# A change to a kernel

A Trainium2 kernel in raw Bass. Each change is traced through the code before it is run; then its result is given, and at the end why.

## The inputs

From the reference program:

~~~python
D_MODEL = 1024
BATCH = 1
SEQ = 256
DEPTH = 2
CHUNK = 64
Q_BLOCK = 128
EPS = 1e-6
A_HEADS = 8
A_HEAD_DIM = 64
A_WIDTH = A_HEADS * A_HEAD_DIM
KV_LATENT = 128
IDX_HEADS = 8
IDX_DIM = 64
TOPK_MAX = 256
B_WIDTH = D_MODEL - A_WIDTH
B_GROUPS = 4
B_GROUP_DIM = B_WIDTH // B_GROUPS
SGU_CHUNK = 128
POOL_WINDOWS = (2, 4, 8, 16)
C_GROUPS = len(POOL_WINDOWS)
C_GROUP_DIM = D_MODEL // C_GROUPS
N_GROUPS = 4
EXPERTS_PER_GROUP = 8
N_EXPERTS = N_GROUPS * EXPERTS_PER_GROUP
TOP_K_IN_GROUP = 2
D_EXPERT = 256
IN_SIZES = (A_WIDTH, KV_LATENT, IDX_HEADS * IDX_DIM, IDX_DIM, IDX_HEADS, B_WIDTH, B_WIDTH)
D_IN = sum(IN_SIZES)
IN_OFFSETS = tuple(int(o) for o in np.cumsum(IN_SIZES)[:-1])
N_EVEN = (DEPTH + 1) // 2
N_ODD = DEPTH // 2
kernel_name = "hybrid_dsa_sgu_pool_hmoe_trunk"
_drawn_inputs = setup_inputs
def setup_inputs(seed: int = 0) -> dict:
    key = jax.random.key(seed)
    ks = iter(jax.random.split(key, 32))
    f32 = jnp.float32
    D = D_MODEL
    def nrm(shape, scale):
        return jax.random.normal(next(ks), shape, f32) * scale
    def gain(shape):
        return 1.0 + 0.02 * jax.random.normal(next(ks), shape, f32)
    return {
        "x": nrm((BATCH, SEQ, D), 1.0),
        "c": nrm((BATCH, D), 1.0),
        "w_mod": nrm((DEPTH, D, 6 * D), 0.5 * D ** -0.5),
        "b_mod": nrm((DEPTH, 6 * D), 0.02),
        "norm_mix": gain((DEPTH, D)),
        "norm_ffn": gain((DEPTH, D)),
        "w_in": nrm((N_EVEN, D, D_IN), D ** -0.5),
        "kv_norm": gain((N_EVEN, KV_LATENT)),
        "w_kv_up": nrm((N_EVEN, KV_LATENT, 2 * A_HEAD_DIM), KV_LATENT ** -0.5),
        "sgu_norm": gain((N_EVEN, B_WIDTH)),
        "w_s": nrm((N_EVEN, B_GROUPS, SGU_CHUNK, SGU_CHUNK), SGU_CHUNK ** -0.5),
        "b_s": gain((N_EVEN, B_GROUPS, SGU_CHUNK)),
        "w_o": nrm((N_EVEN, D, D), D ** -0.5),
        "w_pool": nrm((N_ODD, C_GROUPS, C_GROUP_DIM, C_GROUP_DIM), C_GROUP_DIM ** -0.5),
        "pool_scale": gain((N_ODD, D)),
        "w_gr": nrm((DEPTH, D, N_GROUPS), D ** -0.5),
        "b_gr": nrm((DEPTH, N_GROUPS), 0.01),
        "w_er": nrm((DEPTH, D, N_EXPERTS), D ** -0.5),
        "b_er": nrm((DEPTH, N_EXPERTS), 0.01),
        "w_gate": nrm((DEPTH, N_EXPERTS, D, D_EXPERT), D ** -0.5),
        "w_up": nrm((DEPTH, N_EXPERTS, D, D_EXPERT), D ** -0.5),
        "w_down": nrm((DEPTH, N_EXPERTS, D_EXPERT, D), D_EXPERT ** -0.5),
        "norm_out": gain((D,)),
    }
def setup_inputs(seed=0):
    import zlib
    import numpy as np
    out = dict(_drawn_inputs(seed))
    spreads = {}
    factors = {'norm_mix': 3.066,
     'norm_ffn': 4.151,
     'kv_norm': 8.0,
     'sgu_norm': 8.0,
     'b_s': 7.337,
     'pool_scale': 5.902,
     'b_gr': 5.43,
     'b_er': 6.461,
     'norm_out': 2.812}
    for name, (base, spread) in spreads.items():
        noise = np.random.default_rng([zlib.crc32(name.encode()), seed]).standard_normal(out[name].shape)
        drawn = base * np.exp(spread * noise) if base else spread * noise
        out[name] = __import__('jax').numpy.asarray(drawn.astype(out[name].dtype))
    for name, factor in factors.items():
        out[name] = (out[name] * factor).astype(out[name].dtype)
    return out
~~~

## The kernel

This version passes the check below. Parts that the changes do not touch are left out, as marked.

~~~python
from contextlib import ExitStack
import concourse.bass as bass
from concourse import mybir
F32 = mybir.dt.float32
F32R = mybir.dt.float32r
I32 = mybir.dt.int32
ALU = mybir.AluOpType
ACT = mybir.ActivationFunctionType
AX = mybir.AxisListType.X
P = 128
EPS = 1e-6
CHUNK = 64
# ... lines 13 to 16 left out
def trunk(nc, x, c, w_mod, b_mod, norm_mix, norm_ffn, w_in, kv_norm, w_kv_up, sgu_norm, w_s, b_s, w_o,
          w_pool, pool_scale, w_gr, b_gr, w_er, b_er, w_gate, w_up, w_down, norm_out, out):
    T, D = x.shape[1:]
    L, NE, _, FE = w_gate.shape
    NG = w_gr.shape[2]
    EG = NE // NG
    TT, KT, FT = T // P, D // P, FE // P
    H, HD = 8, 64
    LAT = kv_norm.shape[1]
    HALF = 512
    SLOTS = 2 * T
    WIN = 64
    PASSES = T // WIN
    PADDED = SLOTS + WIN
# ... lines 31 to 33 left out
    RCOLS = EG + NE
    assert (T, D, L, NE, FE, NG, LAT, BW) == (256, 1024, 2, 32, 256, 4, 128, 512)
    with ExitStack() as ctx:
# ... lines 37 to 40 left out
        CH = 4
        XS = 4
        EDGE, REACH = 16, P + 16
        ring = sb("ring", [P, CH * KT * HALF])
        dn_w = sb("dn_w", [P, 2, FT, D])
        with nc.sbuf_tensor("early_w", [P, KT * HALF], F32) as early_w:
            pass
        xn_parts = sb("xn_parts", [P, 2, TT, D], F32R)
        sel = sb("sel", [P, TT, SLOTS], F32R)
        x_res = sb("x_res", [P, TT, D])
        xn = sb("xn", [P, TT, D])
        hT = sb("hT", [P, KT, T])
        gates = sb("gates", [P, 4, D])
# ... lines 54 to 56 left out
        before = sb("before", [P, P])
        slot_no = sb("slot_no", [P, SLOTS])
        rows = sb("rows", [P, D])
        wroute_room = sb("wroute", [P, L * KT * RCOLS + HD - RCOLS])
        join = sb("join", [P, RCOLS])
        broute = sb("broute", [P, L, RCOLS])
# ... lines 63 to 68 left out
        ab = sb("ab", [P, L, 4, KT])
        cs = sb("cs", [P, 3, KT])
# ... lines 71 to 82 left out
        win_i = sb("win_i", [1, PASSES * NE + 2], I32)
        eid_i = sb("eid_i", [1, PASSES * NE], I32)
        grp_i = sb("grp_i", [1, L], I32)
        ring_w = ring[:, :].rearrange("p (s w m) -> p s w m", s=CH, w=2)
        ring_k = ring[:, :].rearrange("p (s w k f) -> p s w k f", s=CH, w=2, k=KT)
        wroute = wroute_room[:, 0:L * KT * RCOLS].rearrange("p (l k n) -> p l k n", l=L, k=KT)
# ... lines 89 to 104 left out
        ws_raw = ar(3072, 512, g=4)
        score, keep, dist = ar(8192, 512, t=2), ar(8704, 512, t=2), ar(9216, 512, t=2)
        bsb, wsT = ar(9728, 512, g=4), ar(10240, 512, g=4)
        kiT, kT, v2 = ar(10752, 256), ar(11008, 256), ar(11264, 256, t=2)
        xnf = xn[:, :, :].rearrange("p a b -> p (a b)")
        catT = xnf.rearrange("p (k t) -> p k t", k=8)
# ... lines 111 to 116 stand in the diff
        th, gl = hflat[:, 0:FE], hflat[:, FE:2 * FE]
        act_s = hflat[:, 1024:1280].rearrange("p (t f) -> p t f", t=FT)
        actT = [v.rearrange("p (t s) -> p t s", t=FT) for v in (hflat[:, 1280:1536], ar(6656, 256))]
        raw_lg = (stage[:, 1, :], stage[:, 0, :])
        gate_a, gate_b, hot = hflat[:, 512:768], hflat[:, 768:1024], hflat[:, 1536:1792]
        pos_now, slot_gate = hflat[:, 1792:1793], hflat[:, 1793:1795]
# ... lines 123 to 127 left out
        asg1, asg2, asg, tot = v3(270, NE), v3(334, NE), v3(398, NE), rt[:, 526:526 + P]
        bank = [ctx.enter_context(nc.psum_tensor(f"bank{i}", [P, 512], F32)) for i in range(8)]
        mods = [(l, v) for l in range(L) for v in range(6)]
        def halves(vec):
            return [("mod", 2 * mods.index(vec) + part) for part in range(2)]
# ... lines 133 to 135 left out
        ATT, EARLY_W, ARENA_A, ARENA_B = CH, CH + 1, CH + 2, CH + 3
        second_down = [(xn[:, :, :], gates[:, 2 - l:4 - l, :]) for l in range(L)]
        last_down = [[v.rearrange("p t d -> p (t d)").rearrange("p (e t m) -> p e t m", e=2, t=FT) for v in rooms] for rooms in second_down]
        front = [(("mod", 0), 0), (("mod", 1), 1), (("mod", 2), 2), (("mod", 3), 3), (("in", "kv"), ATT), (("in", "qi"), EARLY_W),
                 (m2a, 0), (m2b, 1), (n0a, 2), (("in", "q"), ATT), (("in", "v"), 3), (n0b, 0), (("in", "u"), 1),
                 (("out", 0), EARLY_W), (m4a, 2), (m4b, 0), (("out", 1), 3), (m3a, 2), (m3b, 0), (m5a, 1), (n4b, 2), (m5b, ATT),
                 (n1a, ARENA_A), (n1b, ARENA_B), (n4a, ATT)]
        middle = [(m, slot) for m, slot in zip(halves((1, 2)) + halves((1, 3)) + halves((1, 5)), (0, 1, 3, 2, 0, 1))]
        plan, slots = zip(*front, *middle)
        FIRST = len(front)
        PAIRS = (((0, 2), (1, 3)), ((2, 3), (0, 1)))
        place = {key: n for n, key in enumerate(plan)}
        by_dve = [m2a, m2b, m4b, m3a, m3b, n4b, m5a, m5b]
        by_pe = [("mod", 0), ("mod", 1), ("mod", 2), ("mod", 3), ("in", "kv"), ("in", "qi"), n0a, ("in", "q"), n0b, ("in", "v"), m4a, ("in", "u"),
# ... lines 150 to 155 stand in the diff
        def slot_freed(eng, n):
            past = [plan[i] for i in range(n) if slot_of(i) == slot_of(n)]
            if not past:
                return
            key = past[-1]
            if key in by_dve:
                eng.wait_ge(S["dve_used"], by_dve.index(key) + 1)
            else:
                eng.wait_ge(S["chunk_done"], chunk_no[key] + 1)
        def slot_at(n):
            where = slot_of(n)
            if where in (ARENA_A, ARENA_B):
                return ar((where - ARENA_A) * KT * HALF, KT * HALF)
            return scratch if where == ATT else early_w if where == EARLY_W else ring[:, where * KT * HALF:(where + 1) * KT * HALF]
        def chunk_at(n):
            return slot_at(n).rearrange("p (k n) -> p k n", k=KT)
        def mod_at(n):
            return slot_at(n).rearrange("p (k n) -> p k n", k=KT // 2)
        def arrivals(n):
            return 16 * sum(chunk_dmas[i] for i in range(n + 1) if slot_of(i) == slot_of(n))
# ... lines 176 to 186 left out
        vec_sum[0, 4], vec_sum[0, 3], vec_sum[1, 4] = gates[:, 3, :], gates[:, 2, :], ar(8192, D)
# ... lines 188 to 201 left out
            columns_past = [v for v in past if v not in GATE and (vec in GATE or banks_of(v) == banks_of(vec))]
            if columns_past and columns.index(columns_past[-1]) < 2:
                eng.wait_ge(S["col_turned"], columns.index(columns_past[-1]) + 1)
            elif columns_past:
                eng.wait_ge(S["col_kept"], columns.index(columns_past[-1]) - 1)
# ... lines 207 to 213 stand in the diff
            att_done att_shift att_exp att_ready p_turned pT_ready pv_done cat_act ln_bias
            mix_done sgu_done sgu_kept bT_ready
            lg_done g_shift e_group e_pair_in e_pair asg_ready tot_done tot_ready off_done
            slot_ready sel_ready rows_turned rows_act rows_dve xg_done xg_act xg_dve xw_half win_ready
            row_done row_kept band_ready x_scaled out_dve out_stored scale_ready dve_own pool_own""".split()
        S = {n: sem(n) for n in names}
        chunk_in = [sem(f"chunk_in{i}") for i in range(CH + 4)]
        second_in = (chunk_in[EARLY_W], chunk_in[ATT])
        second_past = (arrivals(place["out", 0]), arrivals(place[n4a]))
        gate_in = [[sem(f"gate_in{l}_{i}") for i in range(2)] for l in range(L)]
        up_in = [[sem(f"up_in{l}_{i}") for i in range(2)] for l in range(L)]
        dn_in = [sem(f"dn_in{l}") for l in range(L)]
        last_in = [(second_in[l], up_in[l][0]) for l in range(L)]
        E = [{n: sem(f"{n}{l}") for n in ("xw_ready", "gate_done", "unit_done", "gu_tanh", "gl_ready", "act_ready", "act_turned",
                                          "actT_ready", "down_done", "y_kept", "y_hi", "y_lo", "places_step", "sel_kept",
                                          "slot_gate", "comb_done")} for l in range(L)]
        POOLED = (2, 3, 6, 7)
        def gather_bank(k):
            return bank[1 if k == 4 else 2 + k % 4]
        def head_at(place):
            return 2 * (place % (H // 2)) + place // (H // 2)
# ... lines 235 to 237 left out
            return PAIRS[l][b]
        def of_pair(view, l, b):
            first, second = pair_slots(l, b)
            return view[:, first:second + 1:second - first]
        EARLY, SMALL, LATE = 5, 3, 5 + 4 * L
# ... lines 243 to 251 stand in the diff
                dst, arrived = chunk_at(n), chunk_in[slot_of(n)]
# ... lines 253 to 260 stand in the diff
                elif what == "kv":
                    sp.dma_start(dst[:, :, 0:LAT], win_in[:, :, KV0:KV0 + LAT]).then_inc(arrived, 16)
                    sp.dma_start(dst[:, :, LAT:LAT + 72], win_in[:, :, KI0:KI0 + 72]).then_inc(arrived, 16)
                else:
                    a = {"qi": QI0, "q": Q0, "v": V0, "u": U0}[what]
                    sp.dma_start(dst, win_in[:, :, a:a + HALF]).then_inc(arrived, 16)
# ... lines 267 to 279 left out
            for n in range(FIRST - 1):
                slot_freed(sp, n)
                if slot_of(n) in (ARENA_A, ARENA_B) or plan[n] == m5b:
# ... lines 283 to 286 left out
            def expert_at(j):
                return sp.value_load(eid_i[0:1, bass.ds(j, 1)], min_val=0, max_val=NE - 2)
            for l in range(L):
                if l == 0:
                    sp.wait_ge(S["dve_used"], by_dve.index(n4b) + 1)
                else:
                    sp.wait_ge(S["mix_done"], 10)
                    down(l, 0)
                    sp.wait_ge(S["chunk_done"], chunk_no["mod", 19] + 1)
                gate_load(l, 0, 0)
                up_load(l, 0, 0)
                if l == 0:
                    slot_freed(sp, place[n4a])
                    chunk(place[n4a])
                    sp.wait_ge(S["dve_used"], by_dve.index(m5a) + 1)
                    sp.wait_ge(S["chunk_done"], chunk_no["out", 1] + 1)
                else:
                    sp.wait_ge(S["chunk_done"], chunk_no["mod", 23] + 1)
# ... lines 305 to 313 left out
                groups = sp.value_load(grp_i[0:1, l:l + 1], min_val=0, max_val=(PASSES - 1) * NE // XS) + NE // XS
# ... lines 315 to 337 left out
                for half in range(2):
                    for e in range(2):
                        sp.dma_start(last_down[l][half][:, e], w_down[l, NE - 2 + e].rearrange("(p t) d -> p t d", t=FT)[:, :, half * HALF:(half + 1) * HALF]
                                     ).then_inc(last_in[l][half], 16)
                if l == 0:
                    for n in range(FIRST, len(plan)):
                        if n >= FIRST + CH:
                            slot_freed(sp, n)
                        else:
                            sp.wait_ge(E[l]["unit_done"], groups * 2 - (slot_of(n) in pair_slots(l, 0)))
# ... lines 348 to 356 left out
        def _(pool):
            own = 0
            def done(ins):
                nonlocal own
                own += 1
                ins.then_inc(S["pool_own"], 1)
                pool.wait_ge(S["pool_own"], own)
            done(pool.memset(ident[:], 0.0))
            done(pool.affine_select(out=ident[:], in_=ident[:], compare_op=ALU.not_equal, fill=1.0, base=0,
                                    pattern=[[-1, P]], channel_multiplier=1))
# ... lines 367 to 378 left out
            pool.dma_start(rows[1:13], b_mod.rearrange("l (v d) -> (l v) d", v=6)).then_inc(S["early_in"], 16)
            for dst, src in ((rows[0:P:32], pool_scale[0].partition_broadcast(4)),
                             (rows[OUT_ROW:OUT_ROW + 1], norm_out.rearrange("(o d) -> o d", o=1)),
                             (rows[GAIN_ROW:GAIN_ROW + 1], norm_mix[1:2])):
                pool.dma_start(dst, src).then_inc(S["early_in"], 16)
            power(0)
# ... lines 385 to 394 stand in the diff
            pool.tensor_scalar(keep, dist, -1.0, 0.0, ALU.mult, ALU.max)
            done(pool.tensor_scalar(dist, dist, 0.0, None, ALU.max))
            done(pool.tensor_tensor(dist, dist, keep, ALU.add))
            done(pool.memset(wsT[CHUNK:P, :, 0:CHUNK], 0.0))
            done(pool.iota(rank[:], [[-1, 8]], base=8, channel_multiplier=0, allow_small_or_imprecise_dtypes=True))
            done(pool.iota(lane[:], [[0, 1]], base=0, channel_multiplier=1, allow_small_or_imprecise_dtypes=True))
            done(pool.tensor_scalar(lane[WIN:P, :], lane[WIN:P, :], -float(WIN), None, ALU.add))
# ... lines 402 to 408 stand in the diff
                pool.dma_start(dst, src, allow_slow_non_contiguous=True).then_inc(S["small_in"], 16)
            pool.wait_ge(S["kv_ms"], 1)
            pool.tensor_tensor(stat[:, 10:12], stat[:, 8:10], mhalf[:], ALU.pow).then_inc(S["kv_inv"], 1)
            pool.wait_ge(S["chunk_done"], chunk_no["in", "q"] + 1)
            for dst, src in ((sgug[:], sgu_norm[0].rearrange("(g p) -> p g", p=P)),
                             (bsb[:, 0:2], b_s[0, 0:2].partition_broadcast(P)),
                             (bsb[:, 2:4], b_s[0, 2:4].partition_broadcast(P)),
                             (gain_col[:, 1], norm_ffn[0].rearrange("(p k) -> p k", k=KT)),
# ... lines 417 to 424 stand in the diff
            pool.wait_ge(S["ln_ms"], 1)
            pool.tensor_tensor(stat[:, 18:20], stat[:, 16:18], mhalf[:], ALU.pow).then_inc(S["ln_inv"], 1)
            inner, first = band[:, :, 0:EDGE], band[:, :, EDGE:EDGE + REACH]
            done(pool.memset(first, 1.0))
            for g in range(4):
                win = 2 ** (g + 1)
                done(pool.affine_select(out=first[:, g, :], in_=first[:, g, :], compare_op=ALU.is_ge, fill=0.0, base=0,
                                        pattern=[[1, REACH]], channel_multiplier=-1))
                done(pool.affine_select(out=first[:, g, :], in_=first[:, g, :], compare_op=ALU.is_ge, fill=0.0, base=win - 1,
                                        pattern=[[-1, REACH]], channel_multiplier=1))
                done(pool.tensor_scalar(inner[:, g, :], first[:, g, 0:EDGE], 1.0 / win, None, ALU.mult))
                for j in range(win - 1):
                    pool.tensor_scalar(first[:, g, j:j + 1], first[:, g, j:j + 1], 1.0 / (j + 1), None, ALU.mult)
# ... lines 438 to 443 stand in the diff
            power(3)
            for t in range(TT):
                pool.wait_ge(S["mean_sq"], 5 + t)
                pool.tensor_tensor(stat[:, 4 + t:5 + t], stat[:, 2 + t:3 + t], mhalf[:, 0:1], ALU.pow).then_inc(S["inv_rms"], 1)
        @block.tensor
        def _(pe):
            def arrived(key):
                n = place[key]
                pe.wait_ge(chunk_in[slot_of(n)], arrivals(n))
                return chunk_at(n)
            def turned(src, t, k, natural):
                return src[:, t, k * P:(k + 1) * P] if natural else src[:, t, :].rearrange("p (q k) -> p k q", k=KT)[:, k]
            def by_quadrant(v, q, natural):
                return v.rearrange("p (k q i) -> p q k i", q=4, i=32)[:, q] if natural else v[:, q * KT * 32:(q + 1) * KT * 32]
            def quadrant(vec, q):
                to = bank[banks_of(vec)[0]][32 * q:32 * q + 32, 0:KT * 32]
                return to.rearrange("p (k i) -> p k i", k=KT) if vec in NATURAL else to
# ... lines 461 to 467 stand in the diff
                    last = part == 1
                    r = ident[:, BIAS_ROW[vec]:BIAS_ROW[vec] + 1].to_broadcast([P, 32])
                    if vec in GATE:
                        for half in range(2):
                            at = slice(half * HALF, (half + 1) * HALF)
                            for q in range(4):
                                k = part * 4 + q
                                ins = pe.matmul(bank[half][32 * q:32 * q + 32, :], cs[:, 2, k:k + 1].to_broadcast([P, 32]),
                                                w[:, q, at], start=not last, stop=last)
                            for q in range(0 if last else 4):
                                part_at = slice(half * HALF + q * P, half * HALF + (q + 1) * P)
                                ins = pe.matmul(bank[half][32 * q:32 * q + 32, q * P:(q + 1) * P], r, rows[:, part_at],
                                                start=False, stop=False)
                    else:
# ... lines 482 to 487 stand in the diff
                        if not last and vec not in late_bias:
                            if vec == turns[0]:
                                pe.wait_ge(S["early_in"], 16 * EARLY)
                            for q in range(4):
                                ins = pe.matmul(quadrant(vec, q), r, by_quadrant(rows[:, :], q, natural), start=False, stop=False)
# ... lines 493 to 506 left out
            def gate(vec, half):
                at = slice(half * HALF, (half + 1) * HALF)
                pe.wait_ge(S["mod_split"], 2 * split.index(vec) + half + 1)
                pe.matmul(bank[half][:, :], pick4[:].to_broadcast([P, P]), gates[:, GATE[vec], at], start=True, stop=True
                          ).then_inc(S["gate_done"], 1)
            def turn(n, natural=False):
                pe.wait_ge(S["xn_ready"], n // 2 + 1)
                for kk in range(4):
                    for k in (2 * kk, 2 * kk + 1):
                        for t in range(TT):
                            a = (k % 2) * T + t * P
                            ins = pe.transpose(bank[2 + kk][:, a:a + P], turned(xn, t, k, natural), ident[:])
                    ins.then_inc(S["xT_done"], 1)
            def pooled():
                pe.wait_ge(S["band_ready"], 1)
                pe.wait_ge(S["xn_ready"], 2)
                for kk in range(4):
                    inner, first = band[:, kk, 0:EDGE], band[:, kk, EDGE:EDGE + REACH]
                    for k in (2 * kk, 2 * kk + 1):
                        a, b = (k % 2) * T, POOLED[kk]
# ... lines 527 to 530 left out
            def turn_raw(l, tiles=range(TT)):
                for t in tiles:
                    pe.wait_ge(S["x_ready"], 2 * TT * l + t + 1)
                    for kk in range(4):
                        for k in (2 * kk, 2 * kk + 1):
                            a = (k % 2) * T + t * P
                            ins = pe.transpose(bank[2 + kk][:, a:a + P], turned(x_res, t, k, False), ident[:])
# ... lines 538 to 549 left out
            def by_channel(key, banks, first_done, before_second):
                w = arrived(key)
                for m in range(4):
# ... lines 553 to 557 left out
                    if m == 1:
                        ins.then_inc(first_done, 1)
                        if key == ("in", "qi"):
# ... lines 561 to 574 left out
            ins.then_inc(S["gain_row"], 1)
# ... lines 576 to 578 left out
            w = arrived(("in", "kv"))
# ... lines 580 to 586 left out
            by_channel(("in", "qi"), (6, 7), S["qi_done"], (S["gain_ready"], 1))
# ... lines 588 to 607 left out
            ins.then_inc(S["ws_turned"], 1)
# ... lines 609 to 617 left out
            pe.wait_ge(S["wsT_copied"], 1)
# ... lines 619 to 630 left out
            def project_v(t):
                w = arrived(("in", "v"))
# ... lines 633 to 636 left out
            def project_u(i):
                w = arrived(("in", "u"))
# ... lines 639 to 644 left out
            def turn_p(v):
# ... lines 646 to 652 left out
                for i in range(4):
                    src = att0[:, places[i], :] if v < 2 else att1[:, places[i % 2], (i // 2) * P:(i // 2 + 1) * P]
                    ins = pe.transpose(b[:, i * P:(i + 1) * P], src, ident[:])
# ... lines 656 to 693 left out
            for half in range(2):
                w = arrived(("out", half))
                for part, t in ((0, 0), (0, 1), (1, 0), (1, 1)) if half == 0 else ((0, 0), (1, 0), (0, 1), (1, 1)):
                    if half == 0 and (part, t) == (1, 0):
                        pe.wait_ge(S["bT_ready"], 1)
                    if half == 1 and (part, t) == (0, 0):
                        reduce((0, 3))
                    for k in range(4 * part, 4 * part + 4):
                        ins = pe.matmul(bank[(3, 4, 6, 7)[2 * half + t]][:, :], catT[:, k, t * P:(t + 1) * P], w[:, k, :],
                                        start=(k == 0), stop=(k == KT - 1))
                    if part == 1:
# ... lines 705 to 708 left out
            def rows_of(pair, b):
                for r, v in enumerate(pair):
                    for t in range(TT):
                        ins = pe.matmul(bank[b][:, r * T + t * P:r * T + (t + 1) * P], v[:, t:t + 1].to_broadcast([P, P]), ident[:],
                                        start=True, stop=True)
# ... lines 714 to 720 stand in the diff
                                        start=(k == 0), stop=(k == KT - 1))
                        if k == KT - 1:
                            ins.then_inc(S["fold_done"], 1)
                def raw_logits():
                    for n, k in enumerate(by_arrival):
                        hT_ready(2 * l + 2, k)
                        at = (l * KT + k) * RCOLS
                        ins = pe.matmul(bank[6][HD * (n % 2):HD * (n % 2) + HD, 0:T], wroute_room[:, at:at + HD], hT[:, k, :],
                                        start=(n < 2), stop=(n >= KT - 2))
                    ins.then_inc(S["lg_done"], 1)
                def join_halves():
                    pe.wait_ge(S["xn_part1"], 3 * l + 2)
                    for t in range(TT):
                        ins = pe.matmul(bank[6][:, T + t * 64:T + t * 64 + RCOLS], raw_lg[l][:, t * P:(t + 1) * P], join[:], start=True, stop=True)
# ... lines 735 to 747 left out
                pe.matmul(bank[6][0:NE, P:2 * P], a0, ones[:], start=True, stop=False)
                pe.matmul(bank[6][0:NE, P:2 * P], a1, ones[:], start=False, stop=True).then_inc(S["tot_done"], 1)
                pe.matmul(b[:, 0:NE], before[:], a0, start=True, stop=False)
                pe.matmul(b[:, NE:2 * NE], ones[:], a0, start=False, stop=False)
                pe.matmul(b[:, NE:2 * NE], before[:], a1, start=False, stop=False)
                pe.wait_ge(S["tot_ready"], l + 1)
                pe.matmul(b[:, 0:2 * NE].rearrange("p (r e) -> p r e", r=2), tot[0:NE, :],
                          before[0:NE, 0:NE].unsqueeze(1).to_broadcast([NE, 2, NE]), start=False, stop=True).then_inc(S["off_done"], 1)
                pe.matmul(bank[6][:, 0:NE], tot[0:NE, :], before[0:NE, 0:NE], start=True, stop=True)
                pe.matmul(bank[6][:, NE:2 * NE], ones[:], a0, start=True, stop=False)
                pe.matmul(bank[6][:, NE:2 * NE], ones[:], a1, start=False, stop=True).then_inc(S["off_done"], 1)
# ... lines 759 to 765 left out
                def gathered(k, t):
                    for part in range(2):
                        ins = pe.matmul(gather_bank(k)[:, :], turned(xn_parts[:, part], t, k, False), sel[:, t, :],
                                        start=(t == 0 and part == 0), stop=(t == TT - 1 and part == 1))
# ... lines 770 to 784 left out
            def experts(l):
# ... lines 786 to 839 left out
                def combine(p, b, last=False):
# ... lines 841 to 844 left out
                    for n in range(2):
                        pe.wait_ge(e["y_lo"], p * 2 + (n + 1))
                        for t in range(TT):
                            for part in range(2):
                                ins = pe.matmul(bank[4 + 2 * n + t][:, :], sel[:, b, t * P:(t + 1) * P],
                                                xn_parts[:, part, b, n * HALF:(n + 1) * HALF],
                                                start=(isinstance(p, int) and p == 0 and part == 0), stop=(last and part == 1))
# ... lines 852 to 882 left out
                groups = pe.value_load(grp_i[0:1, l:l + 1], min_val=0, max_val=(PASSES - 1) * NE // XS) + NE // XS
# ... lines 884 to 910 left out
        def _(act):
            def parts(vec):
                act.wait_ge(S["chunk_done"], chunk_no["mod", 2 * mods.index(vec) + 1] + 1)
# ... lines 914 to 919 left out
            def keep_column(vec):
                if vec in reduced:
                    act.wait_ge(S["reduced"], reduced.index(vec) + 1)
                else:
                    act.wait_ge(S["chunk_done"], chunk_no["mod", 2 * mods.index(vec) + 1] + 1)
                act.copy(blocks(stage_of(vec), vec), by_block(bank[banks_of(vec)[0]][:, 0:KT * 32], vec)).then_inc(S["col_kept"], 1)
            def squares(n):
                for half in range(2):
                    for t in range(TT):
# ... lines 929 to 932 left out
                        at = slice(half * HALF, (half + 1) * HALF)
                        act.activation(ar((9216 if n else 0) + t * D + half * HALF, HALF), x_res[:, t, at], ACT.Square,
                                       accum_out=stat[:, 20 + 2 * half + t:21 + 2 * half + t]).then_inc(S["square_sum"], 1)
            def modulated(n, l, which, dst, shifted=True):
# ... lines 937 to 940 left out
                for k in range(4):
                    act.wait_ge(S["xT_done"], 4 * n + k // 2 + 1)
                    src, a = bank[(POOLED[k // 2] if n == 2 else 2 + k // 2)][:, (k % 2) * T:(k % 2 + 1) * T], ab[:, l, which, k:k + 1]
                    if shifted:
                        ins = act.activation(dst[:, k, :], src, ACT.Identity, scale=a, bias=ab[:, l, which + 1, k:k + 1])
                    else:
                        ins = act.activation(dst[:, k, :], src, ACT.Identity, scale=a)
                    ins.then_inc(S["hT_act"], 1)
            act.wait_ge(S["c_in"], 16)
            act.activation(cs[:, 1, :], cs[:, 0, :], ACT.Tanh, scale=0.5).then_inc(S["c_tanh"], 1)
# ... lines 951 to 957 left out
            act.wait_ge(S["chunk_done"], chunk_no["in", "kv"] + 1)
# ... lines 959 to 966 left out
            for i, ready in enumerate((S["qi_done"], None)):
                if ready is not None:
                    act.wait_ge(ready, 1)
                else:
                    act.wait_ge(S["chunk_done"], chunk_no["in", "qi"] + 1)
                act.copy(flat(qiT[:, 2 * i:2 * i + 2, :]), bank[6 + i][:, :]).then_inc(S["qi_kept"], 1)
            act.wait_ge(S["ws_turned"], 1)
# ... lines 974 to 976 left out
            act.copy(wsT[CHUNK:P, :, CHUNK:P], turned_ws[CHUNK:P, :, CHUNK:P]).then_inc(S["wsT_copied"], 1)
# ... lines 978 to 1023 left out
            def keep_heads(t):
                act.wait_ge(S["pv_done"], 2 * t + 2)
                for b in range(2):
                    at = slice(b * HD, (b + 1) * HD)
                    act.copy(catT[at, 0:4, t * P:(t + 1) * P], bank[3 + b][at, :].rearrange("p (k q) -> p k q", k=4)
# ... lines 1029 to 1068 left out
            def experts(l):
                e = E[l]
                def window(p, b):
                    for h in range(2):
                        start = act.value_load(win_i[0:1, bass.ds(p * 2 + h, 1)], min_val=0, max_val=SLOTS)
# ... lines 1074 to 1085 left out
                def high_y(p, b):
                    if not isinstance(p, int) or p >= 2:
                        act.wait_ge(e["comb_done"], p - 1)
                    for n in range(2):
                        at = slice(n * HALF, (n + 1) * HALF)
                        act.wait_ge(e["y_kept"], p * 2 + (n + 1))
                        act.copy(xn_parts[:, 0, b, at], y_s[:, b, at]).then_inc(e["y_hi"], 1)
# ... lines 1093 to 1108 left out
                def gathered(k):
                    act.wait_ge(S["xg_done"], KT * l + k + 1)
                    act.activation(xgT[:, k, 0:SLOTS], gather_bank(k)[:, :], ACT.Identity,
                                   scale=ab[:, l, 2, k:k + 1], bias=ab[:, l, 3, k:k + 1]).then_inc(S["xg_act"], 1)
                for part, ready in enumerate((S["xw_half"], e["xw_ready"])):
                    at = slice(4 * part, 4 * part + 4)
                    gathered(4 * part), gathered(4 * part + 2)
                    if part == 0:
                        act.wait_ge(S["win_ready"], l + 1)
                        starts = [act.value_load(win_i[0:1, h:h + 1], min_val=0, max_val=SLOTS) for h in range(2)]
                    act.wait_ge(S["xg_act"], 4 * l + 2 * part + 2)
                    act.wait_ge(S["xg_dve"], 4 * l + 2 * part + 2)
                    for h in range(2):
                        ins = act.copy(xw[:, 0, h, at], xgT[:, at, bass.ds(starts[h], WIN)])
                    ins.then_inc(ready, 1)
                groups = act.value_load(grp_i[0:1, l:l + 1], min_val=0, max_val=(PASSES - 1) * NE // XS) + NE // XS
# ... lines 1125 to 1141 left out
        def _(dve):
            own = 0
            def done(ins):
                nonlocal own
                own += 1
                ins.then_inc(S["dve_own"], 1)
                dve.wait_ge(S["dve_own"], own)
            tt, ts, stt = dve.tensor_tensor, dve.tensor_scalar, dve.scalar_tensor_tensor
            def mean_square(n):
                dve.wait_ge(S["square_sum"], 2 * TT * n + TT)
                done(ts(stat[:, 0:2], stat[:, 20:22], 1.0 / D, EPS, ALU.mult, ALU.add))
                dve.wait_ge(S["square_sum"], 2 * TT * n + 2 * TT)
                stt(stat[:, 2:4], stat[:, 22:24], 1.0 / D, stat[:, 0:2], ALU.mult, ALU.add).then_inc(S["mean_sq"], 1)
# ... lines 1155 to 1172 left out
            def shift_column(l, which):
                column = turned_column((l, which // 2 * 3), 0)
                if (l, which) == (1, 0):
                    dve.wait_ge(S["band_ready"], 1)
# ... lines 1177 to 1196 left out
            def modulated(n, l, which, dst, shifted=True):
                for k in range(4, KT):
                    dve.wait_ge(S["xT_done"], 4 * n + k // 2 + 1)
                    src, a = bank[(POOLED[k // 2] if n == 2 else 2 + k // 2)][:, (k % 2) * T:(k % 2 + 1) * T], ab[:, l, which, k:k + 1]
                    if shifted:
                        ins = ts(dst[:, k, :], src, a, ab[:, l, which + 1, k:k + 1], ALU.mult, ALU.add)
                    else:
                        ins = ts(dst[:, k, :], src, a, None, ALU.mult)
                    ins.then_inc(S["hT_dve"], 1)
            def accumulate(vec, part, steps=range(KT // 2)):
                acc, r = vec_sum[vec], BIAS_ROW[vec]
                key = halves(vec)[part]
                if part == 0 and vec == (0, 2):
                    done(ts(acc, rows[:, :], ident[:, r:r + 1], None, ALU.mult))
                elif part == 0:
                    dve.wait_ge(S["bias_kept"], ((0, 3), (0, 5)).index(vec) + 1)
                dve.wait_ge(chunk_in[slot_of(place[key])], arrivals(place[key]))
                for kk in steps:
                    k = part * (KT // 2) + kk
                    w = mod_at(place[key])[:, kk, :]
                    if kk == 0 and part == 1 and halves(vec)[0] in by_pe:
                        ins = ts(acc, w, cs[:, 2, k:k + 1], None, ALU.mult)
                    else:
                        ins = stt(acc, w, cs[:, 2, k:k + 1], acc, ALU.mult, ALU.add)
                    if kk < KT // 2 - 1:
                        done(ins)
                    else:
                        ins.then_inc(S["dve_used"], 1)
                        dve.wait_ge(S["dve_used"], by_dve.index(key) + 1)
            def residual(gate, n, b, tmp, ready, value):
                t, at = n % 2, slice(n // 2 * HALF, (n // 2 + 1) * HALF)
                dve.wait_ge(ready, value)
                y = tmp[:, t * HALF:(t + 1) * HALF]
                done(tt(y, bank[b][:, :], gates[:, gate, at], ALU.mult))
                ins = tt(x_res[:, t, at], x_res[:, t, at], y, ALU.add)
# ... lines 1232 to 1235 left out
            done(stt(cs[:, 1, :], cs[:, 1, :], 1.0, cs[:, 0, :], ALU.add, ALU.mult))
            ts(cs[:, 2, :], cs[:, 1, :], 0.5, None, ALU.mult).then_inc(S["csb_ready"], 1)
# ... lines 1238 to 1240 left out
            dve.wait_ge(S["gain_row"], 1)
# ... lines 1242 to 1245 left out
            dve.tensor_copy(gain_col[:, 3, :], spread.rearrange("p (k i) -> p k i", k=KT)[:, :, 0]).then_inc(S["gain_ready"], 1)
# ... lines 1247 to 1336 left out
            dve.wait_ge(S["late_in"], 16 * LATE)
            dve.wait_ge(S["sgu_done"], 1)
            for g in range(4):
                src = bank[3 + g // 2][:, (g % 2) * T:(g % 2 + 1) * T].rearrange("p (n i) -> p n i", n=2)
                ins = stt(catT[:, 4 + g, :].rearrange("p (n i) -> p n i", n=2), src, sgug[:, g:g + 1],
# ... lines 1342 to 1361 left out
            def first_max(oh, src, mx, eq):
                n = src.shape[1]
                top = rt_m[:, 0:n]
                done(dve.tensor_reduce(mx, src, AX, ALU.max))
                done(tt(eq, src, mx.unsqueeze(2).to_broadcast([P, n, EG]), ALU.is_equal))
                done(tt(eq, eq, rank[:].unsqueeze(1).to_broadcast([P, n, EG]), ALU.mult))
                done(dve.tensor_reduce(top, eq, AX, ALU.max))
                done(tt(oh, eq, top.unsqueeze(2).to_broadcast([P, n, EG]), ALU.is_equal))
            def route(l):
# ... lines 1371 to 1382 left out
                done(tt(shift_lg, bank[(0, 7)[l]][:, 0:RCOLS], shift_lg, ALU.add))
                low_parts(0)
                dve.wait_ge(S["lg_done"], 2 * l + 2)
                lg = v3(0, RCOLS)
                for t in range(TT):
                    ins = stt(lg[:, t, :], bank[6][:, T + t * 64:T + t * 64 + RCOLS], stat[:, 4 + t:5 + t], shift_lg, ALU.mult, ALU.add)
                done(ins)
                G1 = NG + 1
                def by_group(a, n):
                    return rt[:, a:a + TT * n * EG].rearrange("p (t g e) -> p t g e", t=TT, g=n)
                def rows8(a, n):
                    return rt[:, a:a + TT * n * EG].rearrange("p (r e) -> p r e", e=EG)
                pg, top1, top2, lead = rt[:, 108:110], rt[:, 80:80 + TT * G1], rt[:, 668:668 + TT * NG], v3(676, NG)
                first_max(rows8(176, G1), rows8(0, G1), top1, rows8(462, G1))
                oh1, oh2, e2 = by_group(176, G1), by_group(552, NG), by_group(112, NG)
                ohg, oh1 = oh1[:, :, 0, 0:NG], oh1[:, :, 1:G1]
                done(stt(e2, oh1, FAR, by_group(0, G1)[:, :, 1:G1], ALU.mult, ALU.add))
                first_max(rows8(552, NG), rows8(112, NG), top2, rows8(462, NG))
                chosen = ohg.unsqueeze(3).to_broadcast([P, TT, NG, EG])
                per_group = [a.rearrange("p t (g e) -> p t g e", g=NG) for a in (asg, asg1, asg2)]
# ... lines 1403 to 1408 left out
                dve.tensor_copy(tot[0:NE, :], bank[6][0:NE, P:2 * P]).then_inc(S["tot_ready"], 1)
                group_top, expert_top = top1.rearrange("p (t g) -> p t g", t=TT)[:, :, 0:1], top1.rearrange("p (t g) -> p t g", t=TT)[:, :, 1:G1]
                tt(v3(90, NG), lg[:, :, 0:NG], group_top.to_broadcast([P, TT, NG]), ALU.subtract).then_inc(S["g_shift"], 1)
# ... lines 1412 to 1416 left out
                off, cnt, counts = rt[:, 690:722], rt[:, 722:723], rt[:, 0:NE]
                slot = [slot1, slot2]
                for a in (asg1, asg2):
                    ins = tt(a, a, bank[7][:, 0:2 * NE].rearrange("p (t e) -> p t e", t=TT), ALU.mult)
# ... lines 1421 to 1425 left out
                for t in range(TT):
                    s1, s2 = slot[0][:, t:t + 1], slot[1][:, t:t + 1]
                    done(ts(pick[:, t, :], slot_no[:], s2, None, ALU.is_equal))
                    stt(sel[:, t, :], slot_no[:], s1, pick[:, t, :], ALU.is_equal, ALU.add).then_inc(S["sel_ready"], 1)
                dve.wait_ge(S["off_done"], 2 * l + 2)
                dve.tensor_copy(off, bank[6][:, 0:NE])
                done(dve.tensor_copy(counts, bank[6][:, NE:2 * NE]))
                done(dve.tensor_reduce(cnt, counts, AX, ALU.max))
                for h in range(2):
                    at = slice(h * WIN, (h + 1) * WIN)
                    ts(pos_off[at], off[at].rearrange("p (m h) -> p h m", h=2)[:, h], 1.0, None, ALU.add)
                    dve.tensor_copy(pos_cnt[at], counts[at].rearrange("p (m h) -> p h m", h=2)[:, h])
                shifts, over = rt[:, 660:660 + PASSES], rt[:, 664:664 + PASSES - 1]
                for p in range(1, PASSES):
                    ins = ts(over[:, p - 1:p], cnt, float(WIN * p), float(WIN), ALU.is_gt, ALU.mult)
# ... lines 1441 to 1445 left out
                for p in range(PASSES):
                    ts(win_i[0:1, p * NE:(p + 1) * NE], off[0:1, :], shifts[0:1, p:p + 1], float(SLOTS), ALU.add, ALU.min)
                ts(grp_i[0:1, l:l + 1], shifts[0:1, 0:1], NE / XS / WIN, None, ALU.mult).then_inc(S["win_ready"], 1)
                dve.wait_ge(S["chunk_done"], chunk_no[n1b if l == 0 else ("mod", 23)] + 1)
                dve.memset(xgT[:, :, SLOTS:PADDED], 0.0)
                for k in range(1, KT, 2):
                    if k == 5:
                        dve.wait_ge(S["e_group"], l + 1)
                        done(dve.tensor_reduce(rt[:, 106:108], v3(98, NG), AX, ALU.add))
# ... lines 1455 to 1462 left out
                    ts(xgT[:, k, 0:SLOTS], gather_bank(k)[:, :], ab[:, l, 2, k:k + 1], ab[:, l, 3, k:k + 1],
                       ALU.mult, ALU.add).then_inc(S["xg_dve"], 1)
                positions()
            def positions():
# ... lines 1467 to 1470 left out
                for q in range(PASSES):
                    at = slice(q * NE // 2, (q + 1) * NE // 2)
                    ins = ts(pos_in[:, at], pos_cnt, pos_row[:, q:q + 1], None, ALU.is_gt)
                done(ins)
                for q in range(PASSES):
                    at = slice(q * NE // 2, (q + 1) * NE // 2)
                    ins = stt(pos[:, at], pos_off, pos_row[:, q:q + 1], pos_in[:, at], ALU.add, ALU.mult)
                done(ins)
            def experts(l):
# ... lines 1480 to 1501 left out
                def keep_y(p, b):
# ... lines 1503 to 1505 left out
                    for n in range(2):
                        at = slice(n * HALF, (n + 1) * HALF)
                        dve.wait_ge(e["down_done"], p * 2 + (n + 1))
                        stt(y_s[:, b, at], bank[n][:, :], slot_gate[:, b:b + 1], gates[:, 2 * l + 1, at], ALU.mult, ALU.mult
                            ).then_inc(e["y_kept"], 1)
                    for n in range(2):
                        at = slice(n * HALF, (n + 1) * HALF)
                        dve.wait_ge(e["y_hi"], p * 2 + (n + 1))
                        tt(xn_parts[:, 1, b, at], y_s[:, b, at], xn_parts[:, 0, b, at].bitcast(F32), ALU.subtract
# ... lines 1515 to 1534 left out
                groups = dve.value_load(grp_i[0:1, l:l + 1], min_val=0, max_val=(PASSES - 1) * NE // XS) + NE // XS
# ... lines 1536 to 1543 left out
            def combined(l):
                for i in range(4):
                    t, at = i % 2, slice((i // 2) * HALF, (i // 2 + 1) * HALF)
                    dve.wait_ge(S["mix_done"], (2, 10)[l] + i + 1)
                    ins = tt(x_res[:, t, at], x_res[:, t, at], bank[4 + i][:, :], ALU.add)
# ... lines 1549 to 1555 left out
            for half in range(2):
                at = slice(half * HALF, (half + 1) * HALF)
                tt(gates[:, 2, at], bank[half][:, :], rows[:, at], ALU.mult).then_inc(S["mod_split"], 1)
# ... lines 1559 to 1566 left out
            done(ts(stat[:, 0:2], stat[:, 20:22], 1.0 / D, EPS, ALU.mult, ALU.add))
            dve.wait_ge(S["row_kept"], 2)
            for t in range(TT):
                at = slice(t * HALF, (t + 1) * HALF)
                tt(xn[:, 0, at], x_res[:, 0, at], gates[:, 0, at], ALU.mult).then_inc(S["x_scaled"], 1)
                dve.wait_ge(S["square_sum"], 2 * TT * 4 + TT + t + 1)
                stt(stat[:, 2 + t:3 + t], stat[:, 22 + t:23 + t], 1.0 / D, stat[:, t:t + 1], ALU.mult, ALU.add).then_inc(S["mean_sq"], 1)
            dve.wait_ge(S["inv_rms"], 6)
            stt(xn[:, 1, :], x_res[:, 1, :], stat[:, 5:6], gates[:, 0, :], ALU.mult, ALU.mult).then_inc(S["out_dve"], 1)
INPUTS = ["x", "c", "w_mod", "b_mod", "norm_mix", "norm_ffn", "w_in", "kv_norm", "w_kv_up", "sgu_norm", "w_s", "b_s", "w_o",
          "w_pool", "pool_scale", "w_gr", "b_gr", "w_er", "b_er", "w_gate", "w_up", "w_down", "norm_out"]
# ... lines 1578 to 1591 left out
~~~

## The check

Each version is built for the chip and then run in the instruction-level simulator with its race detector on. The run must end, and the outputs must be finite and agree with the reference within bounds. A version can fail by a data race, a semaphore race, a deadlock, NaN or inf, wrong values, a read of memory that it has not written, or a refusal by the build. The simulator fills memory that was never written with NaN and refuses most reads of bytes that still belong to an earlier tile. The race detector takes semaphore waits and drains, with what follows from them, as order. Queue order serves between TensorE's matmuls and transposes, except in the row-tile case below; on another engine it does not order a compute instruction's write after an earlier compute instruction's read, whatever the distance. It also counts as data races, when nothing orders them, two engines on one PSUM bank and 32-partition quadrant, reads included; two matmuls from different row tiles of one tiling mode into one bank and quadrant; and two Pool instructions in which different Q7 cores both read or both write the same 16 partitions, the cores being counted from each operand's start partition. A wait on an engine's compute instruction covers its earlier compute instructions. Most reads of SBUF or PSUM bytes last written under another tensor's name are refused, padding included.

## Change 1, to the kernel above

~~~diff
--- before.py
+++ after.py
@@ -111,6 +111,8 @@
         xgT = ar(0, KT * PADDED, k=8)
         y_s, by_token = ar(4608, 2048, b=2), ar(7168, 1024, r=4)
         xw = arena[:, 9216:11264].rearrange("p (b e k s) -> p b e k s", b=2, e=2, k=KT)
+        wgr_raw = [before[:, l * KT * NG:(l + 1) * KT * NG] for l in range(L)]
+        wer_raw = [slot_no[:, l * KT * NE:(l + 1) * KT * NE] for l in range(L)]
         slot1, slot2, gate1, gate2 = rt[:, 724:726], rt[:, 726:728], rt[:, 266:268], rt[:, 268:270]
         hflat = hT[:, :, :].rearrange("p k t -> p (k t)")
         pick = hflat[:, 0:2 * SLOTS].rearrange("p (t s) -> p t s", t=TT)
@@ -150,6 +152,7 @@
                  ("out", 0), ("out", 1), n1a, n1b, n4a] + [m for m, slot in middle]
         assert sorted(by_dve + by_pe, key=str) == sorted(plan, key=str)
         chunk_no = {key: n for n, key in enumerate(by_pe)}
+        LAST_MOD = ("mod", 3)
         chunk_dmas = [2 if key == ("in", "kv") else 1 for key in plan]
         def slot_of(n):
             return slots[n]
@@ -207,7 +210,7 @@
         names = """c_in x_in early_in small_in late_in fold_done consts c_tanh csb_ready
             chunk_done bias_kept dve_used reduced xn_part1 xn_part2 wpool_in mod_split gate_done mod_kept col_turned col_kept ab_ready
             square_sum mean_sq inv_rms xn_ready xT_done hT_act hT_dve x_half x_ready
-            ws_turned wsT_copied gain_row gain_ready
+            ws_turned wsT_copied last_mod gain_row gain_ready
             qi_done qi_kept kv_sq kv_ms kv_inv wkv_ready kv_ready kt_turned kiT_ready kvnT_ready
             kup_done kup_kept q_done q_kept v_done v_kept v_poly v_tanh ln_ms ln_inv vln_ready
             u_done u_kept u_poly u_tanh u_ready score_done score_relu score_added
@@ -243,9 +246,10 @@
         block = ctx.enter_context(nc.Block())
         @block.sync
         def _(sp):
-            sp.dma_start(cs[:, 0, :], c.rearrange("b (p k) -> p (b k)", p=P)).then_inc(S["c_in"], 16)
             for t in range(TT):
                 sp.dma_start(x_res[:, t, :], x[0, t * P:(t + 1) * P, :]).then_inc(S["x_in"], 16)
+                if t == 0:
+                    sp.dma_start(cs[:, 0, :], c.rearrange("b (p k) -> p (b k)", p=P)).then_inc(S["c_in"], 16)
             win_in = w_in[0].rearrange("(p k) n -> p k n", k=KT)
             def chunk(n):
                 kind, what = plan[n]
@@ -253,8 +257,12 @@
                 if kind == "mod":
                     l, v = mods[what // 2]
                     k = what % 2 * (KT // 2)
-                    sp.dma_start(mod_at(n), w_mod[l].rearrange("(p k) n -> p k n", k=KT)[:, k:k + KT // 2, v * D:(v + 1) * D]
-                                 ).then_inc(arrived, 16)
+                    src = w_mod[l].rearrange("(p k) n -> p k n", k=KT)[:, k:k + KT // 2, v * D:(v + 1) * D]
+                    if plan[n] == LAST_MOD:
+                        sp.dma_start(mod_at(n)[:, 0:2], src[:, 0:2]).then_inc(S["last_mod"], 16)
+                        sp.dma_start(mod_at(n)[:, 2:4], src[:, 2:4]).then_inc(arrived, 16)
+                    else:
+                        sp.dma_start(mod_at(n), src).then_inc(arrived, 16)
                 elif kind == "out":
                     sp.dma_start(dst, w_o[0].rearrange("(k p) n -> p k n", p=P)[:, :, what * HALF:(what + 1) * HALF]
                                  ).then_inc(arrived, 16)
@@ -385,10 +393,6 @@
             pool.tensor_tensor(join[:], ident[:, 0:RCOLS], ident[:, HD:HD + RCOLS], ALU.add)
             pool.memset(wroute_room[:], 0.0)
             pool.memset(broute[:, :, NG:EG], FAR)
-            done(pool.memset(before[:], 1.0))
-            done(pool.affine_select(out=before[:], in_=before[:], compare_op=ALU.is_gt, fill=0.0, base=0,
-                                    pattern=[[1, P]], channel_multiplier=-1))
-            done(pool.iota(slot_no[:], [[1, SLOTS]], base=0, channel_multiplier=0, allow_small_or_imprecise_dtypes=True))
             for t in range(TT):
                 done(pool.iota(dist[:, t, :], [[-1, T]], base=t * P, channel_multiplier=1,
                                allow_small_or_imprecise_dtypes=True))
@@ -402,7 +406,7 @@
             pool.memset(win_i[0:1, PASSES * NE:PASSES * NE + 2], 0)
             done(pool.iota(eid_i[:], [[0, PASSES], [1, NE]], base=0, channel_multiplier=0))
             pool.sem_inc(S["consts"], 1)
-            pool.wait_ge(chunk_in[slot_of(3)], arrivals(3))
+            pool.wait_ge(chunk_in[EARLY_W], arrivals(place["in", "qi"]))
             for dst, src in ((kvg[:], kv_norm[0].rearrange("(p o) -> p o", o=1)),
                              (wkv[:, 0, :], w_kv_up[0]),
                              (ws_raw, w_s[0].rearrange("g i j -> i g j"))):
@@ -417,8 +421,8 @@
                              (gain_col[:, 2], norm_ffn[1].rearrange("(p k) -> p k", k=KT))):
                 pool.dma_start(dst, src, allow_slow_non_contiguous=True).then_inc(S["late_in"], 16)
             for l in range(L):
-                for dst, src in ((wroute[:, l, :, 0:NG], w_gr[l].rearrange("(p k) n -> p k n", k=KT)),
-                                 (wroute[:, l, :, EG:RCOLS], w_er[l].rearrange("(p k) n -> p k n", k=KT)),
+                for dst, src in ((wgr_raw[l], w_gr[l].rearrange("(p k) n -> p (k n)", k=KT)),
+                                 (wer_raw[l], w_er[l].rearrange("(p k) n -> p (k n)", k=KT)),
                                  (broute[:, l, 0:NG], b_gr[l].partition_broadcast(P)),
                                  (broute[:, l, EG:RCOLS], b_er[l].partition_broadcast(P))):
                     pool.dma_start(dst, src).then_inc(S["late_in"], 16)
@@ -438,6 +442,15 @@
                 done(pool.tensor_scalar(first[:, g, win - 1:REACH], first[:, g, win - 1:REACH], 1.0 / win, None, ALU.mult))
                 pool.tensor_tensor(inner[:, g, :], inner[:, g, :], ident[:, 0:EDGE], ALU.subtract)
                 done(pool.tensor_tensor(first[:, g, 0:P], first[:, g, 0:P], ident[:], ALU.subtract))
+            pool.wait_ge(S["late_in"], 16 * LATE)
+            for l in range(L):
+                pool.tensor_copy(wroute[:, l, :, 0:NG], wgr_raw[l].rearrange("p (k n) -> p k n", k=KT))
+                ins = pool.tensor_copy(wroute[:, l, :, EG:RCOLS], wer_raw[l].rearrange("p (k n) -> p k n", k=KT))
+            done(ins)
+            done(pool.memset(before[:], 1.0))
+            done(pool.affine_select(out=before[:], in_=before[:], compare_op=ALU.is_gt, fill=0.0, base=0,
+                                    pattern=[[1, P]], channel_multiplier=-1))
+            done(pool.iota(slot_no[:], [[1, SLOTS]], base=0, channel_multiplier=0, allow_small_or_imprecise_dtypes=True))
             pool.sem_inc(S["band_ready"], 1)
             power(1)
             power(2)
@@ -461,7 +474,10 @@
             def vector(vec, parts=(0, 1)):
                 for part in parts:
                     key = halves(vec)[part]
-                    arrived(key)
+                    if key == LAST_MOD:
+                        pe.wait_ge(S["last_mod"], 16)
+                    else:
+                        arrived(key)
                     w = mod_at(place[key])
                     if part == 0:
                         free_banks(pe, vec)
@@ -482,6 +498,8 @@
                         natural = vec in NATURAL
                         for kk in range(4):
                             k = part * 4 + kk
+                            if key == LAST_MOD and kk == 2:
+                                arrived(key)
                             for q in range(4):
                                 ins = pe.matmul(quadrant(vec, q), cs[:, 2, k:k + 1].to_broadcast([P, 32]), by_quadrant(w[:, kk, :], q, natural),
                                                 start=not last and kk == 0, stop=last and kk == 3)
@@ -714,7 +732,7 @@
                 ins.then_inc(S["rows_turned"], 1)
             def route(l):
                 def fold(channels=range(KT)):
-                    pe.wait_ge(S["late_in"], 16 * LATE)
+                    pe.wait_ge(S["band_ready"], 1)
                     pe.wait_ge(S["ab_ready"], 2 * l + 2)
                     for k in channels:
                         ins = pe.matmul(bank[(0, 7)[l]][:, 0:RCOLS], ab[:, l, 3, k:k + 1].to_broadcast([P, P]), wroute[:, l, k, :],
~~~

### Trace

1. Hunks in order.
 - Views `wgr_raw` over `before` and `wer_raw` over `slot_no`.
 - Name `LAST_MOD = ("mod", 3)` and semaphore `last_mod`.
 - The load of `c` goes between the two loads of `x`.
 - The load of plan entry 3 is split into two DMAs, on `last_mod` and on `chunk_in[3]`.
 - The fills of `before` and `slot_no` leave the block ahead of `consts`.
 - Pool's throttle wait moves from `chunk_in[3]` to `chunk_in[EARLY_W]`.
 - Router weights land in the raw views.
 - A new Pool block waits for `late_in`, copies into `wroute`, and fills `before` and `slot_no` ahead of `band_ready`.
 - PE `vector` waits in two steps.
 - PE `fold` waits for `band_ready` instead of `late_in`.

2. Shapes. KT = 8, NG = 4, so each `wgr_raw[l]` is 32 columns, 0:32 and 32:64 of the 128 in `before`. KT*NE = 256, so `wer_raw` is 0:256 and 256:512, and `slot_no` has SLOTS = 512 columns. Both fit exactly or with room. The source `w_gr[l].rearrange("(p k) n -> p (k n)", k=KT)` gives [128, 32], and the expert one gives [128, 256]. Element p, k, n lands at k*NG+n, and `"p (k n) -> p k n"` reads it back at that place. Both views carry their parent's tensor name, so no foreign name is read.

3. Semaphore space. The `names` list holds 106 after the addition. With 8 `chunk_in`, 4 + 4 + 2 for the expert loads and 32 in E, the total is 156. The Trainium skill's overview gives 256 per NeuronCore, of which some are reserved, so one more likely fits.

4. The `c` load. `c_in` still receives 16 from one DMA, and ACT waits `act.wait_ge(S["c_in"], 16)`. `x_in` still receives 16 twice. Its waits are in lines left out, but neither count nor destination changed.

5. The split chunk. `plan[3]` is `("mod", 3)`, so l = 0, v = 1, k = 4, and it occupies slot 3. The first DMA fills `mod_at(n)[:, 0:2]`, giving 16 on `last_mod`. The second fills 2:4, giving 16 on `chunk_in[3]`. `chunk_dmas[3]` is 1, so `arrivals(3)` = 16 still matches. The next user of slot 3 is `("in", "v")` at place 10, with arrivals 32; `("out", 1)` then gives 48. Does any count drift? No: each entry still adds 16 to `chunk_in[3]`.

6. Does PE read a half before its data? The vector is (0, 1), part 1. For kk = 0 and 1 the reads are `w[:, kk, :]` in 0:2, after `pe.wait_ge(S["last_mod"], 16)`. At kk = 2, `arrived(key)` runs before the four matmuls, and kk = 3 follows it. This placement needs (0, 1) to take the `else` branch. The GATE dictionary is left out. The printed `quadrant`, `columns` and `ab` uses fit scale and shift vectors as columns, and `shift_column` takes v = 0 and 3. The printed gates are multiplied in `residual` and `keep_y`, which fits v = 2 and 5. Were (0, 1) a gate vector, its loop would read q = 2, 3 without the second wait, but `free_banks` and the four-kk form belong to scales.

7. Is slot 3 reused too soon now that two DMAs fill it? `slot_freed` for `("in", "v")` waits for `chunk_done` of `("mod", 3)`. PE raises that after both waits, so both writes have landed.

8. The Pool throttle. `place["in", "qi"]` is 5, its slot is EARLY_W, and arrivals = 16. Can other increments meet it? The next load on that slot is `("out", 0)`, issued after `chunk_done` for qi, which follows PE's own wait for those 16. The value 16 therefore has one source. Can it hang? For n = 5 `slot_freed` finds no past user, so nothing printed on SP waits for `small_in`. The small DMAs start later, onto `kvg`, `wkv` and `ws_raw` at 3072:3584. ACT's squares for n = 0 use 0:2048, clear of that.

9. DMA into `before` and `slot_no`. Their early fills are gone, so no earlier write competes. The late DMAs issued are 5 (sgug, two bsb, two gain_col) + 2*4 = 13, and LATE = 5 + 4L = 13. `pool.wait_ge(S["late_in"], 16 * LATE)` waits 208, the full total, so no partial count is trusted.

10. Pool order in the new block. The copies write `wroute` columns 0:4 and 8:40 per k. `pool.memset(wroute_room[:], 0.0)` came long before, with `done` waits after it that cover earlier Pool instructions. Columns 4:8 and the tail keep zero, which `raw_logits` needs when it reads HD = 64 columns. The four copies write disjoint columns, and the last is passed to `done`. That wait covers the other three, so `done(pool.memset(before[:], 1.0))` does not overwrite `wgr_raw` before its read. The same wait protects `wer_raw` from the iota. The GPSIMD page warns that consecutive Pool instructions are no barrier between cores; here each dependent step sits behind a `done`. All operands are fp32 SBUF starting at partition 0, legal on that engine.

11. `band_ready` is raised by `pool.sem_inc` after `done(iota)`. That wait covers the copies and both fills, so one increment publishes wroute, before and slot_no.

12. Waits of the removed block: who used `consts` to read `before` or `slot_no`? Printed reads are PE's count matmuls in `route` and DVE's `pick` and `sel`. DVE adds `bank[(0, 7)[l]]`, the product of `fold`, so it must follow `fold_done`, which PE raises after waiting for `band_ready`. PE's count matmuls need `asg`, computed by DVE after that add. Both are ordered through it for l = 0, and l = 1 comes later still.

13. Does `raw_logits` read `wroute_room` before `band_ready`? It has no such wait of its own, only `hT_ready`. For l = 1, `pooled` has already waited for `band_ready`. For l = 0 the order of `fold` against `raw_logits` is in lines left out. Earlier, DVE's `late_in` wait could also have covered this read, and that route would not cover Pool's copies. `fold` is defined first and carries the only weight wait in `route`, which suggests it is called first. The point stays open.

14. Deadlock? `band_ready` needs Pool past `ln_ms`, hence the v projection, and past 208 on `late_in`, whose DMAs need `chunk_done` of `("in", "q")`. `fold` for l = 0 also waits `ab_ready` 2, which needs vectors (0, 3) and (0, 4). Their final pieces are loaded after v in the plan. PE has therefore passed v and q before `fold` can matter, and no cycle forms.

15. `broute` still comes by DMA, and DVE waits `late_in` before the SGU product, ahead of route. `gain_col` is covered likewise.

16. Weighing. No printed line yields a certain fault. The riskiest new access is PE's read of `wroute` for l = 0, closed for `fold` by `pe.wait_ge(S["band_ready"], 1)`; for `raw_logits` it rests on an unseen call order, where a data race is the only plausible failure. The forecast is a pass.

Verdict before the run: it passes the check (chance of passing: 85 in 100).

### Result

The version passed the check. It also gave the right result on a Trainium2 chip.

## Why change 1 passed

A near version failed with a semaphore race:

~~~text
SemaphoreRace: PE (I-707) waits for semaphore $208 chunk_in3 >= 16, which can be met by SP (I-58) (incremented it to 16) and also by SP (I-59) (incremented it to 32): on hardware the wait may pass after either.
~~~

From that version to this one:

~~~diff
--- before.py
+++ after.py
@@ -154,5 +154,5 @@
         chunk_no = {key: n for n, key in enumerate(by_pe)}
         LAST_MOD = ("mod", 3)
-        chunk_dmas = [2 if key in (("in", "kv"), LAST_MOD) else 1 for key in plan]
+        chunk_dmas = [2 if key == ("in", "kv") else 1 for key in plan]
         def slot_of(n):
             return slots[n]
@@ -211,5 +211,5 @@
             chunk_done bias_kept dve_used reduced xn_part1 xn_part2 wpool_in mod_split gate_done mod_kept col_turned col_kept ab_ready
             square_sum mean_sq inv_rms xn_ready xT_done hT_act hT_dve x_half x_ready
-            ws_turned wsT_copied gain_row gain_ready
+            ws_turned wsT_copied last_mod gain_row gain_ready
             qi_done qi_kept kv_sq kv_ms kv_inv wkv_ready kv_ready kt_turned kiT_ready kvnT_ready
             kup_done kup_kept q_done q_kept v_done v_kept v_poly v_tanh ln_ms ln_inv vln_ready
@@ -258,9 +258,10 @@
                     l, v = mods[what // 2]
                     k = what % 2 * (KT // 2)
-                    step = KT // 2 // chunk_dmas[n]
-                    for part in range(chunk_dmas[n]):
-                        at = part * step
-                        sp.dma_start(mod_at(n)[:, at:at + step], w_mod[l].rearrange("(p k) n -> p k n", k=KT)[:, k + at:k + at + step, v * D:(v + 1) * D]
-                                     ).then_inc(arrived, 16)
+                    src = w_mod[l].rearrange("(p k) n -> p k n", k=KT)[:, k:k + KT // 2, v * D:(v + 1) * D]
+                    if plan[n] == LAST_MOD:
+                        sp.dma_start(mod_at(n)[:, 0:2], src[:, 0:2]).then_inc(S["last_mod"], 16)
+                        sp.dma_start(mod_at(n)[:, 2:4], src[:, 2:4]).then_inc(arrived, 16)
+                    else:
+                        sp.dma_start(mod_at(n), src).then_inc(arrived, 16)
                 elif kind == "out":
                     sp.dma_start(dst, w_o[0].rearrange("(k p) n -> p k n", p=P)[:, :, what * HALF:(what + 1) * HALF]
@@ -474,5 +475,7 @@
                 for part in parts:
                     key = halves(vec)[part]
-                    if key != LAST_MOD:
+                    if key == LAST_MOD:
+                        pe.wait_ge(S["last_mod"], 16)
+                    else:
                         arrived(key)
                     w = mod_at(place[key])
@@ -496,6 +499,6 @@
                         for kk in range(4):
                             k = part * 4 + kk
-                            if key == LAST_MOD and kk % 2 == 0:
-                                pe.wait_ge(chunk_in[slot_of(place[key])], arrivals(place[key]) - 16 + 8 * kk)
+                            if key == LAST_MOD and kk == 2:
+                                arrived(key)
                             for q in range(4):
                                 ins = pe.matmul(quadrant(vec, q), cs[:, 2, k:k + 1].to_broadcast([P, 32]), by_quadrant(w[:, kk, :], q, natural),
~~~

PE now starts on the first half of `("mod", 3)` while the second half may still be loading, so the early wait must identify one DMA. The Trainium skill's page on DMA says a DMA's semaphore counts engines that finish independently, and that when two DMAs in flight share one, a wait for the earlier DMA's count can pass before its data has fully landed, because completions of the later one fill the count.

The near version put both halves on `chunk_in[3]`. With two DMAs for that entry, `arrivals` was 32, and PE waited for 32 - 16 + 8*0 = 16 at kk = 0 and 32 at kk = 2. The message names exactly this: `chunk_in3 >= 16` "can be met by SP (I-58)" and by SP (I-59). I-58 and I-59 are likely the two half loads.

Here `mod_at(n)[:, 0:2]` raises `S["last_mod"]` and `mod_at(n)[:, 2:4]` raises `arrived`. PE's `pe.wait_ge(S["last_mod"], 16)` precedes `w[:, 0]` and `w[:, 1]`, and `arrived(key)` at `kk == 2` precedes the rest. Each count of 16 has one source. `chunk_dmas` stays 1 for this entry, so later totals on slot 3 remain 32 for `("in", "v")` and 48 for `("out", 1)`. The rule comes from the skill page and the message agrees.

The trace in hindsight. The forecast was right. Step 5 decided it: 16 on `last_mod`, 16 on `chunk_in[3]`, later totals 32 and 48; step 6 placed both waits before their reads. One remark in step 6 is false: `free_banks` does not belong to scales, since `vector` calls `free_banks(pe, vec)` at part 0 for every vector, before it tests `vec in GATE`. Only the four-kk form is in the `else` branch, so that call says nothing about the branch (0, 1) takes. Recounted: 106 names, 156 semaphores, 13 late DMAs giving 208.

Step 6 rested on the unprinted `GATE`, step 12 on unprinted DVE waits for `fold_done`, step 13 on an unprinted call order. The pass shows no race was found on `wroute`, but not the line that orders `raw_logits` for l = 0. Step 5 did not say why two halves on one semaphore would fail.

To carry over. When one load is split so that a consumer can start on the first part, check that the early wait is on a semaphore that no other DMA in flight raises, unless the wait counts that DMA's full increment too, or that DMA's increment is ordered after the wait or after the first DMA's increment, and that the running totals for later users of the slot still match.
